# A change to a kernel

A Trainium2 kernel in Tile. Each change is traced through the code before it is run; then its result is given, and at the end why.

## The inputs

From the reference program:

~~~python
D_MODEL = 2048
BATCH = 1
SEQ = 256
DEPTH = 1
PLE_DIM = 256
MIX_WIDTH = D_MODEL
HG_KEY = 128
HG_VAL = 128
HG_WIDTH = MIX_WIDTH // 2
HG_HEADS = HG_WIDTH // HG_KEY
ATT_HEAD_DIM = 128
ATT_WIDTH = MIX_WIDTH - HG_WIDTH
ATT_HEADS = ATT_WIDTH // ATT_HEAD_DIM
DILATED_BRANCHES = ((128, 1), (512, 4), (2048, 16))
ATT_BLOCK = 128
CHUNK = 64
D_FF = 5632
CONV_WIDTH = 3
EPS = 1e-6
IN_SIZES = (HG_WIDTH, HG_WIDTH, HG_WIDTH, HG_WIDTH, ATT_WIDTH, ATT_WIDTH, ATT_WIDTH)
IN_COLS = sum(IN_SIZES)
MEM_LEN = 256
HEAD_DIM = 128
N_CONV_GROUPS = 4
CONV_W = N_CONV_GROUPS * HEAD_DIM
CONV_K = 31
N_FOX_HEADS = 8
FOX_W = N_FOX_HEADS * HEAD_DIM
N_MEM_HEADS = 4
MEM_W = N_MEM_HEADS * HEAD_DIM
MIX_W = CONV_W + FOX_W + MEM_W
Q_BLOCK = 128
FORGET_BIAS_INIT = 2.0
D_IN = 3 * CONV_W + 4 * FOX_W + N_FOX_HEADS + 2 * MEM_W
_drawn_inputs = setup_inputs
def setup_inputs(seed=0):
    out = dict(first_inputs(seed))
    for name, value in second_inputs(seed + 1).items():
        if name != "x":
            out[name + "_2"] = value
    return out
def setup_inputs(seed=0):
    import zlib
    import numpy as np
    out = dict(_drawn_inputs(seed))
    spreads = {}
    factors = {'conv_b': 3.489,
     'mem_2': 3.391,
     'norm_g_2': 4.972,
     'mem_norm_g_2': 8.0,
     'b_f_2': 64.0,
     'conv_b_2': 39.043,
     'conv_ln_g_2': 42.152,
     'conv_ln_b_2': 171.871,
     'w_mem_kv_2': 3.228}
    for name, (base, spread) in spreads.items():
        noise = np.random.default_rng([zlib.crc32(name.encode()), seed]).standard_normal(out[name].shape)
        drawn = base * np.exp(spread * noise) if base else spread * noise
        out[name] = __import__('jax').numpy.asarray(drawn.astype(out[name].dtype))
    for name, factor in factors.items():
        out[name] = (out[name] * factor).astype(out[name].dtype)
    return out
~~~

## The kernel

This version passes the check below. Parts that the changes do not touch are left out, as marked.

~~~python
from collections import deque
from contextlib import ExitStack
import numpy as np
import concourse.bass as bass
import concourse.tile as tile
from concourse import mybir
from concourse._compat import with_exitstack
F32 = mybir.dt.float32
F32R = mybir.dt.float32r
U32 = mybir.dt.uint32
AF = mybir.ActivationFunctionType
ALU = mybir.AluOpType
AX = mybir.AxisListType
T = 256
D = 2048
DFF = 5632
KT = 16
EPS = 1e-6
SCALE = 128.0 ** -0.5
NEG = -1.0e30
LEVELS = (1, 2, 4, 8, 16, 32, 64)
VECS = [
# ... lines 23 to 26 left out
VOFF = {}
# ... lines 28 to 31 left out
NVEC = _o
C_TRI, C_CAUS, C_LNC, C_LV = 0, 128, 256, 640
NCONST = 640 + 64 * len(LEVELS)
def constants():
    c = np.zeros((128, NCONST), np.float32)
    i = np.arange(128)
    c[:, C_TRI:C_TRI + 128] = i[:, None] <= i[None, :]
    c[:, C_CAUS:C_CAUS + 128] = np.where(i[None, :] <= i[:, None], 0.0, NEG)
    t = np.arange(256)
    d = t[:, None] - t[None, :]
    n = (d >= 0) * ((d <= 128) * 1.0 + ((d <= 512) & (d % 4 == 0)) + ((d <= 2048) & (d % 16 == 0)))
    lnc = np.where(n > 0, np.log(np.maximum(n, 1.0)), NEG).astype(np.float32)
    c[:, C_LNC:C_LNC + 128] = lnc[:128, :128]
    c[:, C_LNC + 128:C_LNC + 384] = lnc[128:]
    for n, L in enumerate(LEVELS):
        t = i[i // L % 2 == 1]
        c[:, C_LV + 64 * n:C_LV + 64 * (n + 1)] = (i[:, None] // (2 * L) == t // (2 * L)) & (i[:, None] // L % 2 == 0)
    return c
def selectors():
    c = np.zeros((8, 1024), np.float32)
    for h in range(8):
        c[h, 128 * h:128 * (h + 1)] = 1.0
    return c
@with_exitstack
def body(ctx: ExitStack, tc: tile.TileContext, A: dict, out: bass.AP):
    nc = tc.nc
    pe, dve, act, pool, sp = nc.tensor, nc.vector, nc.scalar, nc.gpsimd, nc.sync
    cp = ctx.enter_context(tc.tile_pool(name="cp", bufs=1))
    rp = ctx.enter_context(tc.tile_pool(name="rp", bufs=3))
    wp = ctx.enter_context(tc.tile_pool(name="wp", bufs=4))
    gp = ctx.enter_context(tc.tile_pool(name="gp", bufs=30))
    qp = ctx.enter_context(tc.tile_pool(name="qp", bufs=6))
    st = ctx.enter_context(tc.tile_pool(name="st", bufs=20))
    pm = ctx.enter_context(tc.tile_pool(name="pm", bufs=2, space=bass.MemoryType.PSUM))
    pb = ctx.enter_context(tc.tile_pool(name="pb", bufs=4, space=bass.MemoryType.PSUM))
    cst = cp.tile([128, NCONST], F32, name="cst")
    vec = cp.tile([128, NVEC], F32, name="vec")
    ones = cp.tile([128, 128], F32, name="ones")
    epst = cp.tile([128, 1], F32, name="epst")
    bft = cp.tile([8, 1], F32, name="bft")
    mkT = cp.tile([128, 4, T], F32, name="mkT")
    mv = cp.tile([128, 2, 512], F32, name="mv")
    ident = cp.tile([128, 128], F32, name="ident")
    wfl = cp.tile([128, KT, 8], F32, name="wfl")
    def V(name, i, n=1):
        return vec[:, VOFF[name] + i:VOFF[name] + i + n]
    def G(name, shape=(128, 4, T), dt=F32):
        return gp.tile(list(shape), dt, tag="s", name=name)
    def Q1(name, n=T):
        return qp.tile([128, n], F32, tag="q", name=name)
    def small(n, name="sm"):
        return st.tile([128, 16], F32, tag="sm", name=name)[:, 0:n]
    def PM(name, shape=(128, 4, T)):
        return pm.tile(list(shape), F32, tag="m", name=name)
    def PB(name, shape):
        return pb.tile(list(shape), F32, tag="b", name=name)
    def bc(ap, n, axis=1):
        return ap.unsqueeze(axis).to_broadcast([ap.shape[0], n, ap.shape[1]] if axis == 1 else [ap.shape[0], ap.shape[1], n])
    def f32(ap):
        return ap.bitcast(F32)
    class Pair:
        def __init__(self, name, shape=(128, 4, T)):
            self.hi, self.lo = G(name + "h", shape, F32R), G(name + "l", shape, F32R)
        def put(self, ix, src):
            act.copy(out=self.hi[ix], in_=src)
            dve.tensor_tensor(out=self.lo[ix], in0=src, in1=f32(self.hi[ix]), op=ALU.subtract)
        def put_scaled(self, ix, src, col):
            act.activation(out=self.hi[ix], in_=src, func=AF.Copy, scale=col)
            dve.scalar_tensor_tensor(out=self.lo[ix], in0=src, scalar=col, in1=f32(self.hi[ix]), op0=ALU.mult, op1=ALU.subtract)
    ALL = slice(None)
    chunks = deque()
    raws = deque()
    pieces = deque()
    def queue_cols(w, k_tiles, c0, order=None, n=512, per=4):
        starts = order if order is not None else range(0, k_tiles, per)
        for k0 in starts:
            nk = min(per, k_tiles - k0)
            chunks.append((w[k0 * 128:(k0 + nk) * 128, c0:c0 + n].rearrange("(k p) f -> p k f", p=128), nk, k0))
    def load(most=3):
        while chunks and len(raws) < most:
            src, nk, k0 = chunks.popleft()
            t = rp.tile([128, nk, 512], F32, tag="raw", name="raw")
            sp.dma_start(out=t, in_=src)
            raws.append([t, nk, k0, 0])
    def pump(ahead=3):
        while len(pieces) < ahead:
            load()
            if not raws:
                return
            t, nk, k0, at = raws[0]
            if len(chunks) + len(raws) <= KT // 4:
                hi, lo = G("lwh", (128, 2, 512), F32R), G("lwl", (128, 2, 512), F32R)
            else:
                hi = wp.tile([128, 2, 512], F32R, tag="hi", name="hi")
                lo = wp.tile([128, 2, 512], F32R, tag="lo", name="lo")
            src = t[:, at:at + 2, :]
            act.copy(out=hi, in_=src)
            dve.tensor_tensor(out=lo, in0=src, in1=f32(hi), op=ALU.subtract)
            pieces.append((hi, lo, k0 + at))
            raws[0][3] += 2
            if raws[0][3] == nk:
                raws.popleft()
                load()
    def next_piece():
        pump(1)
        p = pieces.popleft()
        return p
    w_in, w_out, w_up, w_down = (A[n][0] for n in ("w_in", "w_out", "w_up", "w_down"))
    w_pe, w_pg, w_in2, w_pw = (A[n][0] for n in ("w_pe", "w_pg", "w_in_2", "w_conv_pw_2"))
    w_kv, w_out2 = A["w_mem_kv_2"][0], A["w_out_2"][0]
    HF, HQ, HI, HG, AQ, AK, AV = 1024, 0, 2048, 3072, 4096, 5120, 6144
    queue_cols(w_in, 4, HF, per=2)
    queue_cols(w_in, KT, HF, (4, 8, 12))
    for c in (HQ, HI, HF + 512, HQ + 512, HI + 512, AQ, AK, AV, AQ + 512, AK + 512, AV + 512, HG, HG + 512):
        queue_cols(w_in, KT, c)
    KO = (8, 12, 0, 4)
    for g in range(4):
        queue_cols(w_out, KT, g * 512, KO)
    queue_cols(w_kv, KT, 0)
    queue_cols(w_kv, KT, 512)
    for j in range(11):
        queue_cols(w_up, KT, j * 512)
        queue_cols(w_up, KT, DFF + j * 512)
    for g in range(4):
        queue_cols(w_down, 44, g * 512)
    for g in range(4):
        queue_cols(w_pe, 2, g * 512)
    for g in range(4):
        queue_cols(w_pg, KT, g * 512)
    CA, CB, CG, FQ, FK, FV, FL, FG, MQ, MG = 0, 512, 1024, 1536, 2560, 3584, 4608, 4616, 5640, 6152
    ORDER2 = (CB, CA, FQ, FK, FV, FQ + 512, FK + 512, FV + 512, MQ, FG, FG + 512, MG, CG)
# ... lines 163 to 165 left out
    YO = (4, 8, 12, 0)
    for g in range(4):
        queue_cols(w_out2, KT, g * 512, YO)
    lanes = (deque(), deque())
    def spawn(g, lane=0):
        lanes[lane].append(g)
        return g
    def step():
        for lane in lanes:
            for _ in range(len(lane)):
                g = lane.popleft()
                try:
                    next(g)
                    lane.append(g)
                    break
                except StopIteration:
                    continue
    def until(g, cond):
        while not cond():
            next(g)
    def join(*gs):
        for g in gs:
            while any(g in lane for lane in lanes):
                step()
    def fm(rhs, n_k=KT, need=None):
        ps = PM("fm")
        done = 0
        while done < n_k:
            hi, lo, k0 = next_piece()
            if need is not None:
                need(k0)
            for kk in range(2):
                k = k0 + kk
                u, i = rhs[k // 4], k % 4
                for f in range(4):
                    fs = slice(f * 128, (f + 1) * 128)
                    pe.matmul(ps[:, f, :], lhsT=hi[:, kk, fs], rhs=u.hi[:, i, :], start=(done == 0 and f % 2 == 0),
                              stop=False, skip_group_check=True)
                    pe.matmul(ps[:, f, :], lhsT=hi[:, kk, fs], rhs=u.lo[:, i, :], start=False, stop=False,
                              skip_group_check=True)
                    pe.matmul(ps[:, f, :], lhsT=lo[:, kk, fs], rhs=u.hi[:, i, :], start=False, stop=(done == n_k - 1),
                              skip_group_check=True)
                done += 1
                if kk == 0:
                    pump()
                step()
        return ps
    def tm(lhs, n_k=KT, need=None):
        ps = PM("tm", (128, 2, 512))
        done = 0
        while done < n_k:
            hi, lo, k0 = next_piece()
            if need is not None:
                need(k0)
            for kk in range(2):
                k = k0 + kk
                u, i = lhs[k // 4], k % 4
                for t in range(2):
                    ts = slice(t * 128, (t + 1) * 128)
                    pe.matmul(ps[:, t, :], lhsT=u.hi[:, i, ts], rhs=hi[:, kk, :], start=(done == 0), stop=False)
                    pe.matmul(ps[:, t, :], lhsT=u.hi[:, i, ts], rhs=lo[:, kk, :], start=False, stop=False)
                    pe.matmul(ps[:, t, :], lhsT=u.lo[:, i, ts], rhs=hi[:, kk, :], start=False, stop=(done == n_k - 1))
                done += 1
                if kk == 0:
                    pump()
                step()
        return ps
    def rms(ss, n, width, name):
        r = small(width, name)
        act.activation(out=r, in_=ss, func=AF.Sqrt, scale=1.0 / n, bias=epst[:, 0:1])
        dve.reciprocal(out=r, in_=r)
        return r
    def scaled(ps, rb, name):
        z = G(name)
        dve.tensor_tensor(out=z, in0=ps, in1=bc(rb, 4), op=ALU.mult)
        return z
    def token_scaled(ps, r, name):
        z = G(name, (128, 2, 512))
        for t in range(2):
            act.activation(out=z[:, t, :], in_=ps[:, t, :], func=AF.Copy, scale=r[:, t:t + 1])
        return z
    def load_tokens(src, name, c, q):
        t = G(name, (128, 2, 512))
        q.dma_start(out=t, in_=src[:, c * 512:(c + 1) * 512].rearrange("(t p) f -> p t f", p=128))
        return t
    def token_rms(ts, name, res):
        ss = small(8, name)
        for c in range(4):
            for t in range(2):
                x = ts[c][:, t, :]
                act.activation(out=x, in_=x, func=AF.Square, accum_out=ss[:, 4 * t + c:4 * t + c + 1])
                yield
        s2 = small(2, name)
        dve.tensor_reduce(out=s2, in_=ss.rearrange("p (t c) -> p t c", c=4), axis=AX.X, op=ALU.add)
        r = rms(s2, D, 2, name)
        dgs = []
        for t in range(2):
            dg = Q1("dg", 128)
            dve.tensor_scalar(out=dg, in0=ident, scalar1=r[:, t:t + 1], scalar2=None, op0=ALU.mult)
            dgs.append(dg)
        yield
        yield
        ps = PB("rb_ps", (128, T))
        for t in range(2):
            pe.matmul(ps[:, t * 128:(t + 1) * 128], lhsT=ones, rhs=dgs[t], start=True, stop=True)
        yield
        rb = Q1(name)
        dve.tensor_copy(out=rb, in_=ps)
        res["r"], res["rb"] = r, rb
    def transposed(tt, c, gname, raw, pair):
        for b in range(2):
            if b:
                yield
            ps = PB("tr", (128, 2, T))
            for a in range(2):
                for t in range(2):
                    cs = slice((2 * b + a) * 128, (2 * b + a + 1) * 128)
                    pe.transpose(out=ps[:, a, t * 128:(t + 1) * 128], in_=tt[:, t, cs], identity=ident)
            for a in range(2):
                i = 2 * b + a
                pair.put_scaled((ALL, i, ALL), ps[:, a, :], V(gname, 4 * c + i))
            if raw is not None:
                dve.tensor_copy(out=raw[:, 2 * b:2 * b + 2, :], in_=ps)
    mixT = [None] * 4
    gates, on_t, hst = {}, {}, {}
    def hgrn(hh):
        f, q, v = hst.pop((hh, "f")), hst.pop((hh, "q")), hst.pop((hh, "v"))
        k = G("hk")
        dve.tensor_scalar(out=k, in0=f, scalar1=-1.0, scalar2=1.0, op0=ALU.mult, op1=ALU.add)
        yield
        SD = G("SD", (128, 2, 4, 128))
        SO = G("SO", (128, 4, 128))
        Q = G("hQ")
        dve.tensor_tensor(out=Q, in0=q, in1=f, op=ALU.mult)
        yield
        for b in range(2):
            sl = slice(b * 128, (b + 1) * 128)
            ps = PB("sc", (128, 4, 128))
            for h in range(4):
                pe.matmul(ps[:, h, :], lhsT=k[:, h, sl], rhs=q[:, h, sl], start=True, stop=True)
            yield
            dve.tensor_tensor(out=SD[:, b], in0=ps, in1=bc(ident, 4), op=ALU.mult)
        yield
        tot = f.rearrange("p h t -> p (h t)")
# ... lines 310 to 337 left out
        ps = PB("sc", (128, 4, 128))
        for h in range(4):
            pe.matmul(ps[:, h, :], lhsT=k[:, h, 0:128], rhs=Q[:, h, 128:256], start=True, stop=True)
        act.copy(out=SO, in_=ps)
        yield
        yield
        ss = small(8, "hss")
# ... lines 345 to 363 left out
        on = G("on", (128, 2, 4, 128))
# ... lines 365 to 369 left out
        on, sg = on_t.pop(hh), gates.pop(hh)
# ... lines 371 to 385 left out
    def attend(qT, kT, v, score, dst, full=False):
# ... lines 387 to 418 left out
        for p in range(2):
            o = PB("ao", (128, 2, T))
            for a in range(2):
# ... lines 422 to 424 left out
                if full:
                    pe.matmul(o[:, a, :], lhsT=v[:, 1, vs], rhs=P1[:, h, :], start=False, stop=True)
                else:
                    pe.matmul(o[:, a, 128:256], lhsT=v[:, 1, vs], rhs=P1[:, h, :], start=False, stop=True)
            yield
            dst(o, p)
    def qk(ps, qT, kT, t, h0, n, w, extra=None):
        for a in range(n):
            pe.matmul(ps[:, a, :], lhsT=qT[:, h0 + a, t * 128:(t + 1) * 128], rhs=kT[:, h0 + a, 0:w],
                      start=True, stop=(extra is None))
            if extra is not None:
                extra(ps[:, a, :], h0 + a, w)
    def dil_score(ps, z, qT, kT, t, h0, n, w):
        qk(ps, qT, kT, t, h0, n, w)
        m = cst[:, C_LNC:C_LNC + 128] if t == 0 else cst[:, C_LNC + 128:C_LNC + 384]
        return lambda: dve.scalar_tensor_tensor(out=z, in0=ps, scalar=SCALE, in1=bc(m, n), op0=ALU.mult, op1=ALU.add)
    def mem_score(ps, z, qT, kT, t, h0, n, w):
        qk(ps, qT, kT, t, h0, n, w)
        return lambda: act.activation(out=z, in_=ps, func=AF.Copy, scale=SCALE)
    def evac_group(ps, M, ss, g, add=False):
        for t in range(2):
            o = M[g][:, t, :]
            if add:
                dve.tensor_tensor(out=o, in0=ps[:, t, :], in1=o, op=ALU.add)
                jk = G("junk", (128, 512))
                act.activation(out=jk, in_=o, func=AF.Square, accum_out=ss[:, 4 * t + g:4 * t + g + 1])
            else:
                dve.tensor_copy(out=o, in_=ps[:, t, :])
                act.activation(out=ps[:, t, :], in_=o, func=AF.Square, accum_out=ss[:, 4 * t + g:4 * t + g + 1])
    def rms_b(ps, n, name):
        r = Q1(name)
        act.activation(out=r, in_=ps, func=AF.Sqrt, scale=1.0 / n, bias=epst[:, 0:1])
        dve.reciprocal(out=r, in_=r)
        return r
    def boundary(M, ss, post, hT, after, slack=0):
        s2 = small(2, "bs")
        dve.tensor_reduce(out=s2, in_=ss.rearrange("p (t g) -> p t g", g=4), axis=AX.X, op=ALU.add)
        r = rms(s2, D, 2, "br")
        def scale(c):
            dve.tensor_scalar(out=M[c][:, 0, :], in0=M[c][:, 0, :], scalar1=r[:, 0:1], scalar2=None, op0=ALU.mult)
            act.activation(out=M[c][:, 1, :], in_=M[c][:, 1, :], func=AF.Copy, scale=r[:, 1:2])
        def products(c, b):
            ps = PB("bd", (128, 2, T))
            for a in range(2):
                cs = slice((2 * b + a) * 128, (2 * b + a + 1) * 128)
                for t in range(2):
                    pe.transpose(out=ps[:, a, t * 128:(t + 1) * 128], in_=M[c][:, t, cs], identity=ident)
            return ps
        scale(0)
        for _ in range(3 + slack):
            yield
        for c in range(4):
            for b in range(2):
# ... lines 478 to 481 left out
                for a in range(2):
                    i = 2 * b + a
                    h = hT[c][:, i, :]
                    dve.scalar_tensor_tensor(out=h, in0=ps[:, a, :], scalar=V(post, 4 * c + i), in1=h, op0=ALU.mult, op1=ALU.add)
                for _ in range(slack):
                    yield
                after(c, b)
                if slack:
                    yield
    def new_M(name):
        return [G(name, (128, 2, 512)) for _ in range(4)]
    def squares(src, have, done):
        tot = None
        for j in range(4):
            while len(have) <= j:
                yield
            sq = G("sq")
            pool.tensor_tensor(out=sq, in0=src[j], in1=src[j], op=ALU.mult)
            if tot is not None:
                pool.tensor_tensor(out=tot, in0=tot, in1=sq, op=ALU.add)
            else:
                tot = sq
            yield
            yield
        pool.tensor_tensor(out=tot[:, 0:2, :], in0=tot[:, 0:2, :], in1=tot[:, 2:4, :], op=ALU.add)
        for _ in range(5):
            yield
        acc = PB("acc", (128, T))
        for a in range(2):
            pe.matmul(acc, lhsT=ones, rhs=tot[:, a, :], start=(a == 0), stop=(a == 1))
        done.append(rms_b(acc, D, "rb"))
    with tc.manual_schedule():
        act.dma_start(out=ident, in_=A["ident"])
        act.dma_start(out=vec, in_=A["vecs"])
        hT = [G(f"hT{j}") for j in range(4)]
        uT = [Pair(f"uT{j}") for j in range(4)]
        x_t = [load_tokens(A["x"][0], "xt", 0, sp)]
        load(2)
        x_t.append(load_tokens(A["x"][0], "xt", 1, sp))
        load()
        x_t += [load_tokens(A["x"][0], "xt", c, sp) for c in (2, 3)]
        dve.memset(ones, 1.0)
        dve.memset(epst, EPS)
        act.copy(out=epst, in_=epst)
        act.dma_start(out=wfl, in_=A["w_fl"])
        act.dma_start(out=cst, in_=A["consts"])
        act.dma_start(out=bft, in_=A["b_f_2"])
        ready = []
        one = {}
        def start():
            for c in range(4):
                yield from transposed(x_t[c], c, "ln_mix_pre", hT[c], uT[c])
                ready.append(c)
                yield
            yield from token_rms(x_t, "xs", one)
        g = spawn(start())
        until(g, lambda: ready)
        pump()
        ps = fm(uT, need=lambda k0: until(g, lambda: len(ready) > k0 // 4))
        ps2 = fm(uT)
        join(g)
        del x_t
        r1, rb1 = one["r"], one["rb"]
        lbe = small(16, "lbe")
        lg = V("lb_logits", 0, 8)
        lb, omlb = cp.tile([128, 8], F32, name="lb"), cp.tile([128, 8], F32, name="omlb")
        dve.tensor_tensor(out=lbe[:, 0:8], in0=lg, in1=lg, op=ALU.subtract)
        act.activation(out=lbe[:, 0:8], in_=lbe[:, 0:8], func=AF.Exp)
        dve.reciprocal(out=lbe[:, 8:16], in_=lbe[:, 0:8])
        dve.tensor_tensor(out=lbe[:, 8:16], in0=lbe[:, 8:16], in1=lbe[:, 0:8], op=ALU.mult)
        dve.tensor_tensor(out=lb, in0=lbe[:, 8:16], in1=lbe[:, 8:16], op=ALU.subtract)
        dve.tensor_scalar(out=omlb, in0=lb, scalar1=-1.0, scalar2=1.0, op0=ALU.mult, op1=ALU.add)
        hg = []
        for hh in range(2):
            z = scaled(fm(uT) if hh else ps, rb1, "hf")
            act.activation(out=z, in_=z, func=AF.Sigmoid)
            for h in range(4):
                c = 4 * hh + h
                dve.tensor_scalar(out=z[:, h, :], in0=z[:, h, :], scalar1=omlb[:, c:c + 1], scalar2=lb[:, c:c + 1],
                                  op0=ALU.mult, op1=ALU.add)
            hst[hh, "f"] = z
            z = scaled(fm(uT) if hh else ps2, rb1, "hq")
            ps = ps2 = None
            act.activation(out=z, in_=z, func=AF.Silu)
# ... lines 566 to 569 left out
        def dst1(i):
            def dst(o, p):
                if mixT[i] is None:
                    mixT[i] = Pair("mx")
                mixT[i].put((ALL, slice(2 * p, 2 * p + 2), ALL), o)
            return dst
        at = []
        for hh in range(2):
            qT = scaled(fm(uT), rb1, "aq")
            kT = scaled(fm(uT), rb1, "ak")
            v = token_scaled(tm(uT), r1, "av")
            join(*hg, *at)
            at.append(spawn(attend(qT, kT, v, dil_score, dst1(2 + hh))))
            del qT, kT, v
        og = []
        for hh in range(2):
            z = scaled(fm(uT), rb1, "hg")
            act.activation(out=z, in_=z, func=AF.Silu)
            gates[hh] = z
            og.append(spawn(hgrn_out(hh)))
        del uT, z
        mem = {}
        def memory():
            m_t = [load_tokens(A["mem_2"][0], "memt", c, pool) for c in range(4)]
            mT = []
            yield
            for c in range(4):
                mT.append(Pair("mT"))
                for _ in transposed(m_t[c], c, "mem_norm_g_2", None, mT[c]):
                    yield
                    yield
                yield
                yield
            mem["T"] = mT
            for _ in token_rms(m_t, "ms", mem):
                yield
                yield
        def mixed_need(k0):
            if k0 // 4 >= 2:
                join(at[k0 // 4 - 2])
            else:
                join(og[k0 // 4])
        M = new_M("mixed")
        ss = small(8, "mss")
        for g in range(4):
            evac_group(tm(mixT, need=mixed_need), M, ss, g)
            if g == 0:
                mg = spawn(memory())
        del mixT
        join(mg)
        uT = [None] * 4
        ready = []
        def after_b(c, b):
            if b == 0:
                uT[c] = Pair("uT")
            for i in (2 * b, 2 * b + 1):
                uT[c].put_scaled((ALL, i, ALL), hT[c][:, i, :], V("ln_ffn_pre", 4 * c + i))
            if b:
                ready.append(c)
        g = spawn(boundary(M, ss, "ln_mix_post", hT, after_b, 1))
        rbs = []
        step()
        sqg = spawn(squares(hT, ready, rbs), 1)
        dve.tensor_tensor(out=mkT, in0=fm(mem["T"]), in1=bc(mem["rb"], 4), op=ALU.mult)
        ps = tm(mem["T"])
# ... lines 635 to 640 left out
        def up(s, half, j, br):
# ... lines 642 to 652 left out
            if half == 0:
                act.activation(out=y, in_=y, func=AF.Gelu_apprx_tanh)
                br.append(y)
            else:
                yield
                dve.tensor_tensor(out=br[0], in0=br[0], in1=y, op=ALU.mult)
                gT.append(br[0])
        ug = None
        for j in range(11):
            br = []
            for half in range(2):
                ps = fm(uT)
                join(sqg)
                s = scaled(ps, rbs[0], "up")
                if ug is not None:
                    join(ug)
                ug = spawn(up(s, half, j, br))
                del s
        del uT, br
        pp = {}
        def embed():
            p_t = G("p", (128, 2, 256))
            pool.dma_start(out=p_t, in_=A["p"][0, 0].rearrange("(t p) f -> p t f", p=128))
            for _ in range(8):
                yield
            ps = PB("ptr", (128, 2, T))
            for k in range(2):
                for t in range(2):
                    pe.transpose(out=ps[:, k, t * 128:(t + 1) * 128], in_=p_t[:, t, k * 128:(k + 1) * 128], identity=ident)
            yield
            pp["T"] = Pair("pT", (128, 2, T))
            pp["T"].put((ALL, ALL, ALL), ps)
        pairs = []
        def split():
            for j in range(11):
                if j == 10:
                    join(ug)
                q = Pair("gp")
                for b in range(2):
                    q.put((ALL, slice(2 * b, 2 * b + 2), ALL), gT[j][:, 2 * b:2 * b + 2, :])
                    if b:
                        pairs.append(q)
                        gT[j] = None
                    yield
        sg = spawn(split())
        M = new_M("y")
        ss = small(8, "yss")
        for g in range(4):
            if g == 2:
                eg = spawn(embed())
            evac_group(tm(pairs, 44, lambda k0: until(sg, lambda: len(pairs) > k0 // 4)), M, ss, g)
        join(eg)
        pairs = None
        hP = [None] * 4
        ready = []
        def after_c(c, b):
            if b == 0:
                hP[c] = Pair("hP")
            hP[c].put((ALL, slice(2 * b, 2 * b + 2), ALL), hT[c][:, 2 * b:2 * b + 2, :])
            if b:
                ready.append(c)
        g = boundary(M, ss, "ln_ffn_post", hT, after_c)
        next(g)
        peT = []
# ... lines 717 to 724 left out
        uT = [None] * 4
        u3 = []
        def embedded(ps, j):
            sg = G("sg")
            uT[j] = Pair("uT")
            for b in range(2):
                bs = slice(2 * b, 2 * b + 2)
                act.activation(out=sg[:, bs, :], in_=ps[:, bs, :], func=AF.Sigmoid)
                dve.tensor_tensor(out=sg[:, bs, :], in0=sg[:, bs, :], in1=peT[j][:, bs, :], op=ALU.mult)
                dve.tensor_tensor(out=hT[j][:, bs, :], in0=sg[:, bs, :], in1=hT[j][:, bs, :], op=ALU.add)
                yield
                for i in (2 * b, 2 * b + 1):
                    uT[j].put_scaled((ALL, i, ALL), hT[j][:, i, :], V("norm_g_2", 4 * j + i))
                yield
            u3.append(j)
        rbs = []
        for j in range(4):
            ps = fm(hP, need=lambda k0: until(g, lambda: len(ready) > k0 // 4))
            hg3 = spawn(embedded(ps, j))
            if j == 0:
                sqg = spawn(squares(hT, u3, rbs), 1)
        yT = [None] * 4
        ps = fm(uT, need=lambda k0: until(hg3, lambda: len(u3) > k0 // 4))
        del hP, peT
        ps2 = fm(uT)
        join(sqg)
        rb3 = rbs[0]
        r3 = cp.tile([128, 2], F32, name="r3")
        jk = Q1("jk")
        for t in range(2):
            ts = slice(t * 128, (t + 1) * 128)
            dve.tensor_tensor(out=jk[:, ts], in0=rb3[:, ts], in1=ident, op=ALU.mult)
            dve.tensor_reduce(out=r3[:, t:t + 1], in_=jk[:, ts], axis=AX.X, op=ALU.add)
        cb = scaled(ps, rb3, "cb")
        act.activation(out=cb, in_=cb, func=AF.Sigmoid)
        cu = scaled(ps2, rb3, "ca")
        dve.tensor_tensor(out=cu, in0=cu, in1=cb, op=ALU.mult)
        del cb, ps, ps2
        h3t = []
        def token_major():
            for c in range(4):
                t = G("h3t", (128, 2, 512))
                for k in range(2):
                    ps = PB("h3p", (128, 512))
                    for i in range(4):
                        pe.transpose(out=ps[:, i * 128:(i + 1) * 128], in_=hT[c][:, i, k * 128:(k + 1) * 128], identity=ident)
                    yield
                    act.copy(out=t[:, k, :], in_=ps)
                h3t.append(t)
                hT[c] = None
                yield
        def conv():
# ... lines 777 to 825 left out
        def forget():
# ... lines 827 to 850 left out
            for n in range(8):
                L = 1 << n
# ... lines 853 to 878 left out
        def fox_score(hh):
            def score(ps, z, qT, kT, t, h0, n, w):
                qk(ps, qT, kT, t, h0, n, w)
                b = nbias[hh][t][:, h0:h0 + n, :]
                return lambda: dve.tensor_tensor(out=z, in0=ps, in1=b, op=ALU.add)
            return score
        of = {}
        def dst2(key):
            def dst(o, p):
                if key not in of:
                    of[key] = G("of")
                act.copy(out=of[key][:, 2 * p:2 * p + 2, :], in_=o)
            return dst
        at = []
# ... lines 893 to 905 left out
        def gate(ps, key, i):
            z = scaled(ps, rb3, "gz")
            act.activation(out=z, in_=z, func=AF.Silu)
            yield
            o = of.pop(key)
            yT[i] = Pair("yT")
            for b in range(2):
                bs = slice(2 * b, 2 * b + 2)
                dve.tensor_tensor(out=z[:, bs, :], in0=z[:, bs, :], in1=o[:, bs, :], op=ALU.mult)
                yT[i].put((ALL, bs, ALL), z[:, bs, :])
                yield
# ... lines 917 to 925 left out
        ps = fm([hst.pop("conv")], n_k=4)
        dve.tensor_tensor(out=zc, in0=ps, in1=zc, op=ALU.mult)
        def conv_out(z):
            yT[0] = Pair("yT")
            yield
            for b in range(2):
                bs = slice(2 * b, 2 * b + 2)
                yT[0].put((ALL, bs, ALL), z[:, bs, :])
                yield
# ... lines 935 to 940 left out
        ss = small(8, "oss")
        def evac_out(ps, g, t):
            o = h3t[g][:, t, :]
            dve.tensor_tensor(out=o, in0=ps[:, t, :], in1=o, op=ALU.add)
            act.activation(out=ps[:, t, :], in_=o, func=AF.Square, accum_out=ss[:, 4 * t + g:4 * t + g + 1])
            dve.tensor_tensor(out=o, in0=o, in1=gf[g // 2][:, (g % 2) * 512:(g % 2 + 1) * 512], op=ALU.mult)
        def finish(t):
            s1 = small(1, "fs")
            dve.tensor_reduce(out=s1, in_=ss[:, 4 * t:4 * t + 4], axis=AX.X, op=ALU.add)
            r = rms(s1, D, 1, "fr")
            for g in range(4):
                o = h3t[g][:, t, :]
                if g % 2:
                    act.activation(out=o, in_=o, func=AF.Copy, scale=r[:, 0:1])
                else:
                    dve.tensor_scalar(out=o, in0=o, scalar1=r[:, 0:1], scalar2=None, op0=ALU.mult)
                sp.dma_start(out=out[0, t * 128:(t + 1) * 128, g * 512:(g + 1) * 512], in_=o)
        for g in range(3):
            ps = tm(yT, need=lambda k0: join(yg[k0 // 4]))
            for t in range(2):
                evac_out(ps, g, t)
        ps = PM("tm", (128, 2, 512))
        last = []
        for t in range(2):
            ts = slice(t * 128, (t + 1) * 128)
            for n in range(KT // 2):
                if t == 0:
                    last.append(next_piece())
                hi, lo, k0 = last[n]
                for kk in range(2):
                    u, i = yT[(k0 + kk) // 4], (k0 + kk) % 4
                    pe.matmul(ps[:, t, :], lhsT=u.hi[:, i, ts], rhs=hi[:, kk, :], start=(n + kk == 0), stop=False)
                    pe.matmul(ps[:, t, :], lhsT=u.hi[:, i, ts], rhs=lo[:, kk, :], start=False, stop=False)
                    pe.matmul(ps[:, t, :], lhsT=u.lo[:, i, ts], rhs=hi[:, kk, :], start=False, stop=(n == 7 and kk == 1))
                pump()
            evac_out(ps, 3, t)
            finish(t)
_INS = ["x", "p", "w_in", "w_out", "w_up", "w_down", "w_pe", "w_pg", "mem_2", "w_in_2", "b_f_2", "w_conv_pw_2",
        "w_mem_kv_2", "w_out_2", "final_g_2"]
def kernel(**inputs):
    import concourse.bacc as _bacc
    from concourse.bass_utils import run_bass_kernel_spmd as _run
    nc = _bacc.Bacc("TRN2", target_bir_lowering=False, num_devices=1)
    data = {n: np.ascontiguousarray(inputs[n]) for n in _INS}
    data["b_f_2"] = data["b_f_2"].reshape(8, 1)
    data["vecs"] = np.ascontiguousarray(
        np.concatenate([np.asarray(inputs[n]).reshape(-1, 128) for n, _ in VECS], axis=0).T)
    data["consts"] = constants()
    data["sel"] = selectors()
    data["ident"] = np.eye(128, dtype=np.float32)
    fl = data["w_in_2"][0, :, 4608:4616]
    data["w_fl"] = np.ascontiguousarray(fl.reshape(KT, 128, 8).transpose(1, 0, 2))
    arrays, A = {}, {}
    for n, a in data.items():
        arrays[f"in_{n}"] = a
        A[n] = nc.dram_tensor(f"in_{n}", a.shape, mybir.dt.from_np(a.dtype), kind="ExternalInput").ap()
    out = nc.dram_tensor("out_0", (1, T, D), F32, kind="ExternalOutput").ap()
    with tile.TileContext(nc) as tc:
        body(tc, A, out)
    r = _run(nc, [arrays], core_ids=[0])
    return r.results[0]["out_0"]
~~~

## The check

Each version is built for the chip and then run in the instruction-level simulator with its race detector on. The run must end, and the outputs must be finite and agree with the reference within bounds. A version can fail by a data race, a semaphore race, a deadlock, NaN or inf, wrong values, a read of memory that it has not written, or a refusal by the build. The simulator fills memory that was never written with NaN and refuses most reads of bytes that still belong to an earlier tile. Tile gives a tile its slot at its first write; tiles of one tag take their slots in the order in which the code first writes them, while other ready work may be reordered; a deadlock over slots is found when the kernel is built. The race detector takes semaphore waits and drains, with what follows from them, as order. Queue order serves between TensorE's matmuls and transposes, except in the row-tile case below; on another engine it does not order a compute instruction's write after an earlier compute instruction's read, whatever the distance. It also counts as data races, when nothing orders them, two engines on one PSUM bank and 32-partition quadrant, reads included; two matmuls from different row tiles of one tiling mode into one bank and quadrant; and two Pool instructions in which different Q7 cores both read or both write the same 16 partitions, the cores being counted from each operand's start partition. A wait on an engine's compute instruction covers its earlier compute instructions. Most reads of SBUF or PSUM bytes last written under another tensor's name are refused, padding included.

## Change 1, to the kernel above

~~~diff
--- before.py
+++ after.py
@@ -124,11 +124,12 @@
             else:
                 hi = wp.tile([128, 2, 512], F32R, tag="hi", name="hi")
                 lo = wp.tile([128, 2, 512], F32R, tag="lo", name="lo")
-            src = t[:, at:at + 2, :]
-            act.copy(out=hi, in_=src)
-            dve.tensor_tensor(out=lo, in0=src, in1=f32(hi), op=ALU.subtract)
-            pieces.append((hi, lo, k0 + at))
-            raws[0][3] += 2
+            n = min(2, nk - at)
+            src = t[:, at:at + n, :]
+            act.copy(out=hi[:, 0:n, :], in_=src)
+            dve.tensor_tensor(out=lo[:, 0:n, :], in0=src, in1=f32(hi[:, 0:n, :]), op=ALU.subtract)
+            pieces.append((hi, lo, k0 + at, n))
+            raws[0][3] += n
             if raws[0][3] == nk:
                 raws.popleft()
                 load()
@@ -140,7 +141,9 @@
     w_pe, w_pg, w_in2, w_pw = (A[n][0] for n in ("w_pe", "w_pg", "w_in_2", "w_conv_pw_2"))
     w_kv, w_out2 = A["w_mem_kv_2"][0], A["w_out_2"][0]
     HF, HQ, HI, HG, AQ, AK, AV = 1024, 0, 2048, 3072, 4096, 5120, 6144
-    queue_cols(w_in, 4, HF, per=2)
+    queue_cols(w_in, 1, HF)
+    queue_cols(w_in, 2, HF, (1,))
+    queue_cols(w_in, 4, HF, (2,))
     queue_cols(w_in, KT, HF, (4, 8, 12))
     for c in (HQ, HI, HF + 512, HQ + 512, HI + 512, AQ, AK, AV, AQ + 512, AK + 512, AV + 512, HG, HG + 512):
         queue_cols(w_in, KT, c)
@@ -191,10 +194,10 @@
         ps = PM("fm")
         done = 0
         while done < n_k:
-            hi, lo, k0 = next_piece()
+            hi, lo, k0, n = next_piece()
             if need is not None:
                 need(k0)
-            for kk in range(2):
+            for kk in range(n):
                 k = k0 + kk
                 u, i = rhs[k // 4], k % 4
                 for f in range(4):
@@ -214,10 +217,10 @@
         ps = PM("tm", (128, 2, 512))
         done = 0
         while done < n_k:
-            hi, lo, k0 = next_piece()
+            hi, lo, k0, n = next_piece()
             if need is not None:
                 need(k0)
-            for kk in range(2):
+            for kk in range(n):
                 k = k0 + kk
                 u, i = lhs[k // 4], k % 4
                 for t in range(2):
@@ -244,48 +247,14 @@
         for t in range(2):
             act.activation(out=z[:, t, :], in_=ps[:, t, :], func=AF.Copy, scale=r[:, t:t + 1])
         return z
-    def load_tokens(src, name, c, q):
-        t = G(name, (128, 2, 512))
-        q.dma_start(out=t, in_=src[:, c * 512:(c + 1) * 512].rearrange("(t p) f -> p t f", p=128))
-        return t
-    def token_rms(ts, name, res):
-        ss = small(8, name)
-        for c in range(4):
-            for t in range(2):
-                x = ts[c][:, t, :]
-                act.activation(out=x, in_=x, func=AF.Square, accum_out=ss[:, 4 * t + c:4 * t + c + 1])
-                yield
-        s2 = small(2, name)
-        dve.tensor_reduce(out=s2, in_=ss.rearrange("p (t c) -> p t c", c=4), axis=AX.X, op=ALU.add)
-        r = rms(s2, D, 2, name)
-        dgs = []
+    def row_to_col(rb, name):
+        r = cp.tile([128, 2], F32, name=name)
+        jk = Q1("jk")
         for t in range(2):
-            dg = Q1("dg", 128)
-            dve.tensor_scalar(out=dg, in0=ident, scalar1=r[:, t:t + 1], scalar2=None, op0=ALU.mult)
-            dgs.append(dg)
-        yield
-        yield
-        ps = PB("rb_ps", (128, T))
-        for t in range(2):
-            pe.matmul(ps[:, t * 128:(t + 1) * 128], lhsT=ones, rhs=dgs[t], start=True, stop=True)
-        yield
-        rb = Q1(name)
-        dve.tensor_copy(out=rb, in_=ps)
-        res["r"], res["rb"] = r, rb
-    def transposed(tt, c, gname, raw, pair):
-        for b in range(2):
-            if b:
-                yield
-            ps = PB("tr", (128, 2, T))
-            for a in range(2):
-                for t in range(2):
-                    cs = slice((2 * b + a) * 128, (2 * b + a + 1) * 128)
-                    pe.transpose(out=ps[:, a, t * 128:(t + 1) * 128], in_=tt[:, t, cs], identity=ident)
-            for a in range(2):
-                i = 2 * b + a
-                pair.put_scaled((ALL, i, ALL), ps[:, a, :], V(gname, 4 * c + i))
-            if raw is not None:
-                dve.tensor_copy(out=raw[:, 2 * b:2 * b + 2, :], in_=ps)
+            ts = slice(t * 128, (t + 1) * 128)
+            dve.tensor_tensor(out=jk[:, ts], in0=rb[:, ts], in1=ident, op=ALU.mult)
+            dve.tensor_reduce(out=r[:, t:t + 1], in_=jk[:, ts], axis=AX.X, op=ALU.add)
+        return r
     mixT = [None] * 4
     gates, on_t, hst = {}, {}, {}
     def hgrn(hh):
@@ -511,37 +480,40 @@
             pe.matmul(acc, lhsT=ones, rhs=tot[:, a, :], start=(a == 0), stop=(a == 1))
         done.append(rms_b(acc, D, "rb"))
     with tc.manual_schedule():
-        act.dma_start(out=ident, in_=A["ident"])
-        act.dma_start(out=vec, in_=A["vecs"])
         hT = [G(f"hT{j}") for j in range(4)]
         uT = [Pair(f"uT{j}") for j in range(4)]
-        x_t = [load_tokens(A["x"][0], "xt", 0, sp)]
+        xv = A["xT"]
+        load(1)
+        sp.dma_start(out=hT[0][:, 0:1, :], in_=xv[:, 0:1, :])
+        act.dma_start(out=vec, in_=A["vecs"])
         load(2)
-        x_t.append(load_tokens(A["x"][0], "xt", 1, sp))
-        load()
-        x_t += [load_tokens(A["x"][0], "xt", c, sp) for c in (2, 3)]
+        sp.dma_start(out=hT[0][:, 1:4, :], in_=xv[:, 1:4, :])
+        load(3)
+        for c in range(1, 4):
+            sp.dma_start(out=hT[c], in_=xv[:, 4 * c:4 * c + 4, :])
         dve.memset(ones, 1.0)
         dve.memset(epst, EPS)
         act.copy(out=epst, in_=epst)
+        act.dma_start(out=ident, in_=A["ident"])
         act.dma_start(out=wfl, in_=A["w_fl"])
         act.dma_start(out=cst, in_=A["consts"])
         act.dma_start(out=bft, in_=A["b_f_2"])
         ready = []
-        one = {}
         def start():
-            for c in range(4):
-                yield from transposed(x_t[c], c, "ln_mix_pre", hT[c], uT[c])
-                ready.append(c)
-                yield
-            yield from token_rms(x_t, "xs", one)
+            for k in range(KT):
+                uT[k // 4].put_scaled((ALL, k % 4, ALL), hT[k // 4][:, k % 4, :], V("ln_mix_pre", k))
+                ready.append(k)
+                yield
+        rbs = []
         g = spawn(start())
         until(g, lambda: ready)
-        pump()
-        ps = fm(uT, need=lambda k0: until(g, lambda: len(ready) > k0 // 4))
+        pump(2)
+        ps = fm(uT, need=lambda k0: until(g, lambda: len(ready) > min(k0 + 1, 15)))
+        sqg = spawn(squares(hT, ready, rbs))
         ps2 = fm(uT)
-        join(g)
-        del x_t
-        r1, rb1 = one["r"], one["rb"]
+        join(sqg)
+        rb1 = rbs[0]
+        r1 = row_to_col(rb1, "r1")
         lbe = small(16, "lbe")
         lg = V("lb_logits", 0, 8)
         lb, omlb = cp.tile([128, 8], F32, name="lb"), cp.tile([128, 8], F32, name="omlb")
@@ -590,20 +562,25 @@
         del uT, z
         mem = {}
         def memory():
-            m_t = [load_tokens(A["mem_2"][0], "memt", c, pool) for c in range(4)]
+            m_t = [G("memt") for _ in range(4)]
+            for c in range(4):
+                pool.dma_start(out=m_t[c], in_=A["memT"][:, 4 * c:4 * c + 4, :])
             mT = []
             yield
+            have, done = [], []
+            sq = spawn(squares(m_t, have, done), 1)
             for c in range(4):
                 mT.append(Pair("mT"))
-                for _ in transposed(m_t[c], c, "mem_norm_g_2", None, mT[c]):
-                    yield
-                    yield
-                yield
-                yield
+                for i in range(4):
+                    mT[c].put_scaled((ALL, i, ALL), m_t[c][:, i, :], V("mem_norm_g_2", 4 * c + i))
+                    yield
+                    yield
+                have.append(c)
             mem["T"] = mT
-            for _ in token_rms(m_t, "ms", mem):
-                yield
-                yield
+            while not done:
+                yield
+            mem["rb"] = done[0]
+            mem["r"] = row_to_col(done[0], "rm")
         def mixed_need(k0):
             if k0 // 4 >= 2:
                 join(at[k0 // 4 - 2])
@@ -671,17 +648,12 @@
         del uT, br
         pp = {}
         def embed():
-            p_t = G("p", (128, 2, 256))
-            pool.dma_start(out=p_t, in_=A["p"][0, 0].rearrange("(t p) f -> p t f", p=128))
+            p_t = G("p", (128, 2, T))
+            pool.dma_start(out=p_t, in_=A["pT"])
             for _ in range(8):
                 yield
-            ps = PB("ptr", (128, 2, T))
-            for k in range(2):
-                for t in range(2):
-                    pe.transpose(out=ps[:, k, t * 128:(t + 1) * 128], in_=p_t[:, t, k * 128:(k + 1) * 128], identity=ident)
-            yield
             pp["T"] = Pair("pT", (128, 2, T))
-            pp["T"].put((ALL, ALL, ALL), ps)
+            pp["T"].put((ALL, ALL, ALL), p_t)
         pairs = []
         def split():
             for j in range(11):
@@ -749,12 +721,7 @@
         ps2 = fm(uT)
         join(sqg)
         rb3 = rbs[0]
-        r3 = cp.tile([128, 2], F32, name="r3")
-        jk = Q1("jk")
-        for t in range(2):
-            ts = slice(t * 128, (t + 1) * 128)
-            dve.tensor_tensor(out=jk[:, ts], in0=rb3[:, ts], in1=ident, op=ALU.mult)
-            dve.tensor_reduce(out=r3[:, t:t + 1], in_=jk[:, ts], axis=AX.X, op=ALU.add)
+        r3 = row_to_col(rb3, "r3")
         cb = scaled(ps, rb3, "cb")
         act.activation(out=cb, in_=cb, func=AF.Sigmoid)
         cu = scaled(ps2, rb3, "ca")
@@ -966,7 +933,7 @@
             for n in range(KT // 2):
                 if t == 0:
                     last.append(next_piece())
-                hi, lo, k0 = last[n]
+                hi, lo, k0, _ = last[n]
                 for kk in range(2):
                     u, i = yT[(k0 + kk) // 4], (k0 + kk) % 4
                     pe.matmul(ps[:, t, :], lhsT=u.hi[:, i, ts], rhs=hi[:, kk, :], start=(n + kk == 0), stop=False)
@@ -975,7 +942,7 @@
                 pump()
             evac_out(ps, 3, t)
             finish(t)
-_INS = ["x", "p", "w_in", "w_out", "w_up", "w_down", "w_pe", "w_pg", "mem_2", "w_in_2", "b_f_2", "w_conv_pw_2",
+_INS = ["w_in", "w_out", "w_up", "w_down", "w_pe", "w_pg", "w_in_2", "b_f_2", "w_conv_pw_2",
         "w_mem_kv_2", "w_out_2", "final_g_2"]
 def kernel(**inputs):
     import concourse.bacc as _bacc
@@ -985,6 +952,9 @@
     data["b_f_2"] = data["b_f_2"].reshape(8, 1)
     data["vecs"] = np.ascontiguousarray(
         np.concatenate([np.asarray(inputs[n]).reshape(-1, 128) for n, _ in VECS], axis=0).T)
+    for n, src in (("xT", "x"), ("memT", "mem_2"), ("pT", "p")):
+        a = np.asarray(inputs[src]).reshape(T, -1)
+        data[n] = np.ascontiguousarray(a.T.reshape(-1, 128, T).transpose(1, 0, 2))
     data["consts"] = constants()
     data["sel"] = selectors()
     data["ident"] = np.eye(128, dtype=np.float32)
~~~

### Trace

1. The hunks, in order.
 - `pump`: a piece may hold one k tile; tags hi/lo/s, 4-tuple entries.
 - First `w_in` columns: queued as k tiles 0, 1, 2–3.
 - `fm`, `tm`: loop `range(n)`.
 - `load_tokens`, `token_rms`, `transposed` removed; `row_to_col` added (cp, tag q).
 - Start: `hT` loaded from `xT`; `squares` gives `rb1`.
 - `memory`: loads `memT`, uses `squares` in lane 1.
 - `embed`: loads `pT`, without PSUM.
 - `r3` through `row_to_col`; final loop unpacks four.
 - Host: `xT`, `memT`, `pT` built; `x`, `p`, `mem_2` dropped.

2. Host layouts. `a.T.reshape(-1, 128, T).transpose(1, 0, 2)` puts a[t, 128k+p] at [p, k, t]. For x this is [128, 16, 256], and `hT[c][:, i, t]` takes k = 4c+i, which is what the transposes with `V(gname, 4 * c + i)` gave. `memT` is alike. `p` reshaped to (256, 256) gives [128, 2, 256], the shape of `p_t`. Each slice copied has its destination's shape.

3. Chunks. `queue_cols(w_in, 1, HF)` gives k0=0, nk=1; `(w_in, 2, HF, (1,))` gives k0=1, nk=min(4, 1)=1; `(w_in, 4, HF, (2,))` gives k0=2, nk=2; then 4, 8, 12 with nk=4. The sum is 1+1+2+12 = 16, so `done` reaches exactly `n_k`. `load(1)`, `load(2)`, `load(3)` each add one raw, filling rp's three slots. The fourth raw is loaded only in `pump`, after the `hT` DMAs are already on the SP queue, so its slot wait cannot hold them back.

4. Does anything read the unwritten half of a one-tile piece? `act.copy(out=hi[:, 0:n, :])` and `lo[:, 0:n, :]` write row 0 only; `for kk in range(n)` reads row 0 only. The last loop keeps `range(2)`, but its pieces come from `w_out2` chunks of nk=4, where n is 2. Closed.

5. wp has four slots per tag. `pump(2)` makes pieces 0 and 1. `fm` pops 0, issues its matmuls, and `pump()` makes k0=2 and k0=4: one current plus three ahead. After popping 1, a fifth `hi` needs piece 0's slot, whose matmuls are already issued. They need `uT` column 0, produced by an ACT and a VectorE instruction that stand ahead of the fifth piece's copy and subtract in the two queues. No cycle forms.

6. The need in the first `fm`: `len(ready) > min(k0 + 1, 15)`. At k0=0 it asks for two columns, at k0=1 three, at k0=4 six (k 0–5, covering 4 and 5), at k0=14 sixteen. `start()` appends sixteen before it ends, so `until` never meets StopIteration. `start=(done == 0 and f % 2 == 0)` still fires once per bank, and `stop` at done=15. The Trainium skill (PSUM page) says `first_mm` clears the bits of the whole 2 KiB bank; f=0 and f=1 share a bank, and f=1's first matmul then overwrites. The one-tile piece does not change that order.

7. `squares(hT, ready, rbs)`: `ready` counts k tiles rather than groups of four. Can j=1 read an unloaded `hT[1]`? It is spawned after the first `fm`, when len is 16; all `hT` DMAs were traced earlier, so Tile supplies the data waits. It totals four squared tiles, folds 4 to 2, and two matmuls with `ones` sum the partitions; `rms_b(acc, D)` gives the row on every partition. Pool touches SBUF only. PB has four banks beside PM's four, and acc takes one.

8. `row_to_col`: `rb[:, ts] * ident` reduced along X leaves rb[p, 128t+p] in r[p, t]. `ident` comes by the ACT DMA before first use; both columns of r are written. Both SBUF inputs start at partition 0, legal on VectorE. The cp tiles are named r1, rm, r3, distinct; the growth is a few dozen bytes.

9. gp slots in `memory`, 30 in all. Step 1 issues four `memt` DMAs; `have` grows at steps 10, 18, 26, 34. From step 26 `mT` is complete: hT 4 + mixT 8 + at most m_t 4 + mT 8, at most 24. M[2] is first written after tm number three, at step 32, making M 3, so at most 27. `squares` holds `tot` and one `sq`: at most 29. At step 34 the older `sq` has had its last read, the add into `tot`, before the new tile's first write, so the older one is free: still at most 29. Fold at 36, acc near 41, `row_to_col` at 42, while M[3] comes at step 48: hT 4 + mixT 8 + M 4 + mT 8 = 24. It fits.

10. Can `while not done: yield` spin for ever? `join(mg)` calls `step()`, which advances both lanes, and `squares` sits in lane 1 with all four `have` entries. Spawning from inside lane 0's `next` appends to the other deque before its loop begins. `mem["rb"]` and `mem["r"]` are set before `memory` ends. Closed.

11. q slots: `rb1` persists as before; two `dg` tiles per use go, one `jk` comes. The new load lowers the count. The in-place Square on the token tiles is gone, so `m_t` is only read by ACT, VectorE and Pool.

12. `embed`: `pT` DMA on Pool, then `put` from SBUF; the read takes Tile's wait, and `join(eg)` precedes the printed end of the phase. `put_scaled` on `hT` has three SBUF operands at partition 0, with the [128, 1] column legal as scalar on both engines. F32R outputs are still written as F32R.

13. Attend, boundary, conv, forget, hgrn, hgrn_out and up, in whole or in part, with a few other lines, are left out; the printed lines keep the shapes of `r`, `rb` and `pp["T"]` that they receive.

14. Weighing: no fault found. The riskiest new access is the squares tile in `memory` under the 30-slot tag; the older `sq`, read for the last time before the new one's first write, with M[3] written only after step 42, keeps it at 29 at most. The half-filled piece is closed by `for kk in range(n)`. The forecast is a pass.

Verdict before the run: it passes the check (chance of passing: 88 in 100).

### Result

The version deadlocked.

~~~text
DeadlockException: Deadlock detected!
Tile pTl_11190 (needed by I-11192, InstTensorTensor from kernel.py::97) is waiting for a slot of tag 's' of pool 'gp' (bufs=30); all of that tag's slots are held by gph_10269, gph_10295, gph_10338, gph_10381, gph_10424, gph_10466, gph_10489, gph_10513, gph_10535, gph_10559, gph_10581, gpl_10270, gpl_10296, gpl_10339, gpl_10382, gpl_10425, gpl_10467, gpl_10490, gpl_10514, gpl_10536, gpl_10560, gpl_10582, hT0_90, hT1_91, hT2_92, hT3_93, pTh_11189, p_11119, y_10263, y_10264.
Tile raw_11225 (needed by I-11226, InstDMACopy from kernel.py::114) is waiting for a slot of tag 'raw' (without tag= or offset=, a tile's tag is its name) of pool 'rp' (bufs=3); all of that tag's slots are held by raw_11117, raw_11153, raw_11187.
Tile hi_11273 (needed by I-11275, InstTensorCopy from kernel.py::129) is waiting for a slot of tag 'hi' (without tag= or offset=, a tile's tag is its name) of pool 'wp' (bufs=4); all of that tag's slots are held by hi_11205, hi_11221, hi_11239, hi_11255.
If the tiles on a line above must be live at the same time, raise bufs= for their tag or give some of them another tag.
  line 968, in kernel: with tile.TileContext(nc) as tc:
~~~

## Trying a fix

The first line of the message says `pTl` finds no slot of tag `s`. Its holders are 11 `gp` pairs (22), four `hT`, two `y`, `p` and `pTh`: 30. The pairs stay live for `tm` number four, and `pTl` is the 31st. Before the change the transposes read `p` last, so its slot was free before `put` read PSUM. Now `put((ALL, ALL, ALL), p_t)` reads `p_t` for both halves, so `p_t = G("p", (128, 2, T))` must outlive the first write of `pTl`. VectorE stands at that subtract, ahead of the weight pieces' subtracts; the full `raw` and `hi` tags follow from it. The source needs room outside tag `s`. Two `Q1` tiles supply it without growing a pool or restoring the transposes. For `memory`, step 9's count of at most 29 fits.

~~~diff
--- before.py
+++ after.py
@@ -649,10 +649,12 @@
         pp = {}
         def embed():
-            p_t = G("p", (128, 2, T))
-            pool.dma_start(out=p_t, in_=A["pT"])
+            p_t = [Q1("p") for _ in range(2)]
+            for k in range(2):
+                pool.dma_start(out=p_t[k], in_=A["pT"][:, k, :])
             for _ in range(8):
                 yield
             pp["T"] = Pair("pT", (128, 2, T))
-            pp["T"].put((ALL, ALL, ALL), p_t)
+            for k in range(2):
+                pp["T"].put((ALL, k, ALL), p_t[k])
         pairs = []
         def split():
~~~

Tag `s` now peaks at 22 + 4 + 2 + 2 = 30 in `embed`, the count of the version before the change. `y` number three then gets a slot when the fourth `tm` finishes with pair 0, from pieces already made, as before. The new load is two of six `q` slots, at a time when `rbs[0]` is no longer read by any printed line; left-out holders of `q` are unlikely. A numeric or race fault hidden behind the deadlock is the remaining risk. Chance of passing: 88 in 100.

The patched version passed the check.

The pass confirms that keeping the source of `pTl` outside tag `s` removes the shortage; the patched version was not run on a chip. The patch cures the fault, and none of its lines asks for an order between instructions. It gives up the single `pT` load and single split, each now done in two halves. That left-out holders of `q` are unlikely was a guess at left-out lines.

## Why change 1 failed

The rule that decides the case is Tile's allocation: a tile takes its slot at its first write and keeps it until its last use, so an instruction that reads one tile while writing another needs both slots at once. The description of the check says that the slot is given at the first write. The message shows the rest: `pTl` waits while `p_11119`, which the same instruction reads, holds a slot.

Before the change the PSUM tile `ps` protected these lines: `p_t` was read only by `pe.transpose`, so its slot could be free before the pair's second half was written.

On a chip. The build stops while the instructions are being ordered, so no program exists and nothing reaches a chip.

The trace in hindsight. Step 12 passed over the fault by what it left out. It said of `embed`: "`put` from SBUF; the read takes Tile's wait", and checked the order of the data but counted no slots.

The printed code allowed the count. `split` makes 11 `Pair("gp")`, and `embed` is spawned at `g == 2`, when M[0] and M[1] are written and `hT` is live. That leaves 2 of 30 slots for three tiles.

Step 9 did such a count, but only for `memory`; its 29 is not contradicted by the message or by the run of the patched version. Step 14 is false: it named that place the riskiest and forecast a pass with the tighter place uncounted.

To carry over. When a change drops a PSUM staging tile so that a split reads its SBUF source directly, count the source and both outputs as live together in their tag, at every place changed, with all long-lived holders at that moment.
